# A change to a kernel

A Trainium2 kernel in raw Bass. Each change is traced through the code before it is run; then its result is given, and at the end why.

## The inputs

From the reference program:

~~~python
D_MODEL = 2048
BATCH = 1
SEQ = 256
DEPTH = 1
DEC_BATCH = 8
DEC_SEQ = 1
PAST_LEN = 2048
PAGE_SIZE = 128
GDN_HEADS = 8
GDN_DK = 128
GDN_DV = 128
GDN_CONV = 4
GDN_CHUNK = 64
GDN_QK = GDN_HEADS * GDN_DK
GDN_VW = GDN_HEADS * GDN_DV
CONV_CH = 2 * GDN_QK + GDN_VW
DWA_GROUPS = ((128, 1), (512, 4), (2048, 16))
N_DWA_GROUPS = 3
DWA_HEADS = 4
DWA_DH = 128
DWA_WIDTH = N_DWA_GROUPS * DWA_HEADS * DWA_DH
DWA_BLOCK = 128
ROPE_THETA = 10000.0
D_FF = 5632
N_MOD = 9
NORM_EPS = 1e-6
kernel_name = "hybrid_gdn_dilated_window_decoder_step"
F32 = jnp.float32
~~~

The reference program's inputs, by name, type and shape:

~~~text
x_prompt: float32 [1, 256, 2048]
x_sample: float32 [8, 1, 2048]
state_conv: float32 [1, 8, 3, 3072]
state_delta: float32 [1, 8, 8, 128, 128]
cache_kv_w128: float32 [1, 8, 128, 2, 4, 128]
cache_kv_w512: float32 [1, 8, 512, 2, 4, 128]
cache_kv_w2048: float32 [1, 8, 2048, 2, 4, 128]
c_prompt: float32 [1, 2048]
c_sample: float32 [8, 2048]
w_ada: float32 [1, 2048, 18432]
b_ada: float32 [1, 18432]
norm_ffn1: float32 [1, 2048]
w_ffn1_up: float32 [1, 2048, 11264]
w_ffn1_down: float32 [1, 5632, 2048]
norm_mix: float32 [1, 2048]
w_in: float32 [1, 2048, 12816]
conv_w: float32 [1, 4, 3072]
a_log: float32 [1, 8]
dt_bias: float32 [1, 8]
gdn_norm: float32 [1, 128]
w_proj_a: float32 [1, 1024, 2048]
w_proj_b: float32 [1, 512, 2048]
w_out: float32 [1, 2048, 2048]
norm_ffn2: float32 [1, 2048]
w_ffn2_up: float32 [1, 2048, 11264]
w_ffn2_down: float32 [1, 5632, 2048]
norm_final: float32 [2048]
~~~

## The kernel

This version passes the check below. Parts that the changes do not touch are left out, as marked.

~~~python
from contextlib import ExitStack
import numpy as np
import concourse.bass as bass
from concourse import mybir
F32 = mybir.dt.float32
F32R = mybir.dt.float32r
ALU = mybir.AluOpType
ACT = mybir.ActivationFunctionType
AX = mybir.AxisListType
P = 128
D = 2048
KD = D // P
# ... lines 13 to 18 stand in the diff
DOWN = HALF // 2
NMOD = 9
NADA = NMOD * KD
MW = 10
H = 8
CT = 3 * H
CW = 4
G = 3
S = 4
GS = G * S
# ... lines 29 to 39 left out
PANEL = KD * P
QT = 4
QR = P // QT
AG = 512
ATL = AG // P
RAW = 4
# ... lines 46 to 70 left out
    def slot(self, n):
        assert all(s % n == 0 for s, _ in self.terms)
        return self.base % n
# ... lines 74 to 90 left out
    body, runs = [0], m // AHEAD_RUN
# ... lines 92 to 99 left out
        after = k + 1
        while after < len(body) and body[after] is None:
            after += 1
        yield from ((None, at) for at in range(k + 1, after))
        yield body[k], k
        k = after
BLK = 4
NBLK = BLK * QT
# ... lines 108 to 169 left out
SH1, SC1, GT1, SHM, SCM, GTM, SH2, SC2, GT2 = (KD * i for i in range(NMOD))
T_FF1, T_OUT, T_FF2 = 0, 2 * KD, 3 * KD
PARK = 2
# ... lines 173 to 175 left out
    return sum(x is not None for x in body)
# ... lines 177 to 190 left out
    for body, rounds in plan:
# ... lines 192 to 210 left out
    sl, j = divmod(p, SLOT)
# ... lines 212 to 222 left out
def build(nc, t):
    ctx = ExitStack()
    with ctx:
        top = nc.sbuf_usable_end // 32 * 32
        cursor = [-(-nc.sbuf_base // 64) * 64]
        def place(name, shape, dt=F32, start=None, limit=top):
            if start is not None:
                cursor[0] = start
            offset = cursor[0]
            cursor[0] += -(-4 * int(np.prod(shape)) // 32) * 32
# ... lines 233 to 249 stand in the diff
        gain = place("gain", [KD, MW])
        gate = place("gate", [KD, MW])
        srt = place("srt", [NT])
        rs = place("rs", [NT])
        ys = place("ys", [KD, NS])
        smp = place("smp", [KD, NS])
        warm = place("warm", [1])
        pick = place("pick", [2, HG, QR])
        both = place("both", [HG, QR])
        hot = place("hot", [2 * QR - 1])
        arena = cursor[0]
# ... lines 261 to 284 stand in the diff
        oT = C[:, 2 * H:CT, :]
        oT_at = body + 4 * 2 * H * NT
        Z_at = cursor[0]
        Z = place("Z", [H, NT])
        gt_at = cursor[0]
        gt_hi = place("gt_hi", [KD, NT])
        St = place("St", [H, P])
        late = cursor[0]
# ... lines 293 to 336 left out
        cursor[0] = kdq_at + 4 * HB
# ... lines 338 to 355 left out
        assert cursor[0] <= small_at + 4 * (2 * KD * MW + 2 * NT + 2 * KD * NS)
        ks = place("ks", [G, NT], F32, body, oT_at)
# ... lines 358 to 363 left out
        ogr = place("ogr", [NT], F32, late)
        ogi = place("ogi", [NT])
        osq = place("osq", [H, NT])
# ... lines 367 to 373 stand in the diff
        sm_at = cursor[0]
        sm0 = place("sm0", [G, P])
        sm1 = place("sm1", [G, T])
        pT1 = place("pT1", [2 * G, P])
        awide = place("awide", [2, HG, P], F32, body, oT_at)
# ... lines 379 to 385 left out
        assert cursor[0] <= body + 4 * NT * (G + 6)
        ahi = place("ahi", [H, NT], F32R, Z_at)
        alo = place("alo", [H, NT], F32R, oT_at)
        bhi = place("bhi", [S, NT], F32R, sm_at)
        blo = place("blo", [S, NT], F32R, oB_at)
# ... lines 391 to 397 stand in the diff
        ones = con[:, C_ONE:C_ONE + P]
        eps = par[:, P_EPS:P_EPS + 1]
        acc = ctx.enter_context(nc.psum_tensor("acc", [P, BANKS, 512], F32))
        mp = ctx.enter_context(nc.psum_tensor("mp", [P, 4, 512], F32))
# ... lines 402 to 406 left out
        panel_loaded = [sem(f"panel_loaded{i}") for i in range(RAW)]
        slot_done = [sem(f"slot_done{i}") for i in range(RAW)]
        hi_done = sem("hi_done")
# ... lines 410 to 421 left out
        v_stored = sem("v_stored")
# ... lines 423 to 432 left out
        ada_taken = sem("ada_taken")
# ... lines 434 to 438 left out
        stash_loaded = sem("stash_loaded")
# ... lines 440 to 447 left out
        x_hi = sem("x_hi")
# ... lines 449 to 510 left out
        outer_used = sem("outer_used")
# ... lines 512 to 521 left out
        v_turned = sem("v_turned")
# ... lines 523 to 551 left out
            def link(self, ins):
                ins.then_inc(self.sem, 1)
                self.n += 1
                self.eng.wait_ge(self.sem, self.n)
        def wait_stored(eng, k):
            eng.wait_ge(state_stored[k], 16 * STORES.count(k))
# ... lines 558 to 562 left out
        def _(sp):
            def load(r, src, width=PANEL, first=False):
                if not first:
                    sp.wait_ge(slot_done[r.slot(RAW)], r.turn(RAW).val())
                sp.dma_start(raw[:, r.slot(RAW), 0:width], src).then_inc(panel_loaded[r.slot(RAW)], 16)
            for k in range(RAW):
                load(At(k), t["ada"][4 * ada_group(0) + k], first=True)
            def load_ada(r, g, p):
                if not whole(g):
                    load(r, t["ada"][4 * ada_group(g) + p])
                    return
                first = 4 * (g - g % ATL) + g % ATL
                sp.wait_ge(slot_done[r.slot(RAW)], r.turn(RAW).val())
                sp.dma_start(raw[:, r.slot(RAW), :].rearrange("p (c x) -> p c x", c=ATL),
                             t["ada"][first:first + 13:4, :, AG * p:AG * p + AG].rearrange("c p x -> p c x"))\
                  .then_inc(panel_loaded[r.slot(RAW)], 16)
            def load_early(k):
                load_ada(At(k), k // 4, k % 4)
            def load_block(b):
# ... lines 582 to 588 stand in the diff
                load_early(k)
                if k == AHEAD - 3:
                    load_block(0)
            load_block(1)
            for b in range(NBLK - 1):
                load_early(AHEAD + 2 * b)
                load_early(AHEAD + 2 * b + 1)
                if b + 2 < NBLK:
                    load_block(b + 2)
            def body_loads(body, r0, w, w0, g0, i, early=False):
                n, m = count(body), 0
                for k, x in enumerate(body):
                    if early and k <= PARK:
# ... lines 602 to 644 left out
            for k in range(KD // 2):
                r = r_pb(k)
                sp.wait_ge(slot_done[r.slot(RAW)], r.turn(RAW).val())
                sp.dma_start(raw[:, r.slot(RAW), 0:W_B].rearrange("p (k c) -> p k c", k=2),
                             t["wproj"][2 * k:2 * k + 2, :, W_A:PROJ * P].rearrange("k p c -> p k c"))\
                  .then_inc(panel_loaded[r.slot(RAW)], 16)
# ... lines 651 to 653 left out
            for part in range(4):
                sp.wait_ge(out_ready, (part + 1) * KD // 4)
                k = slice(part * KD // 4, (part + 1) * KD // 4)
                sp.dma_start(t["y"][:, k, :], out[:, k, :]).then_inc(y_stored, 16)
            sp.wait_ge(y_stored, 16 * 4)
            sp.wait_ge(stored, 16 * 3)
            for k in range(3):
                wait_stored(sp, k)
            sp.wait_ge(k_stored, 16 * S)
            sp.wait_ge(v_stored, 16 * S)
        @block.gpsimd
        def _(pool):
# ... lines 666 to 668 left out
            nc.gpsimd.memset(hot[:, QR - 1:QR], 1.0).then_inc(hot_ready, 1)
# ... lines 670 to 678 left out
            nc.gpsimd.tensor_tensor(both[:, :, :], pick[:, 0, :, :], pick[:, 1, :, :], ALU.add)\
              .then_inc(picks_ready, 1)
            pool.wait_ge(x_lo, N_FIRST)
# ... lines 682 to 690 stand in the diff
                load_stash(0, m)
            pool.wait_ge(x_lo, N_FIRST + KD + 1)
            pool.dma_start(spill, h[:, :, :]).then_inc(h_spilled, 16)
# ... lines 694 to 708 left out
            for sl in range(S):
# ... lines 710 to 713 left out
                pool.dma_start(t["v"].rearrange("p (g s) n -> p g s n", s=S)[:, :, sl, :], vs[:, :, :])\
                    .then_inc(v_stored, 16)
# ... lines 716 to 722 left out
        def _(act):
            ch = Chain(act, act_link)
            def split_hi(s, shift, width=PANEL):
                r = raw_place(s, shift)
                act.wait_ge(panel_loaded[r.slot(RAW)], (r.turn(RAW) + 1).val(16))
                act.wait_ge(panel_used, (s + (1 - SPLIT)).val())
                act.activation(whi[:, s.slot(SPLIT), 0:width], raw[:, r.slot(RAW), 0:width], ACT.Copy)\
                   .then_inc(hi_done, 1)
            def wide_copy(dst, n):
# ... lines 732 to 734 left out
                else:
                    act.wait_ge(slot_done[r.slot(RAW)], (r.turn(RAW) + 1).val())
                if n >= 2:
                    act.wait_ge(wide_folded, n - 1)
                act.activation(dst[:, n % 2, :, :], heads(3 * (n % 2)), ACT.Copy).then_inc(wide_copied, 1)
            def done(s):
                act.wait_ge(panel_used, (s + 1).val())
            def copy_rows(g, r):
                if not ends(g):
                    return
                act.wait_ge(slot_done[r.slot(RAW)], (r.turn(RAW) + 1).val())
                if g:
                    act.wait_ge(ada_folded, units(g))
                act.activation(arow[:, :], mp[:, 2, :], ACT.Copy).then_inc(ada_rows, 1)
            def root(n):
                act.wait_ge(square_summed, n)
                act.activation(srt[:, :], mp[:, 0, 0:NT], ACT.Sqrt, scale=1.0 / D, bias=eps)\
# ... lines 752 to 756 left out
            def norm_group(j):
                act.wait_ge(norm_ready, NB * j + 2)
                act.activation(xhi[:, 4 * j:4 * j + 4, T:NT], smp[:, 4 * j:4 * j + 4, :], ACT.Copy).then_inc(x_hi, 1)
                for q in range(4):
# ... lines 761 to 767 stand in the diff
                k = slice(stride * i + q, stride * i + q + 1) if isinstance(i, int) else bass.ds(i * stride + q, 1)
                act.activation(buf[:, q % 2:q % 2 + 1, :], h[:, k, :], ACT.Square).then_inc(square_ready, 1)
            def ready_root():
                act.activation(warm[:, :], par[:, P_EPS:P_EPS + 1], ACT.Sqrt)
            def park_high(r):
                act.wait_ge(panel_loaded[r.slot(RAW)], (r.turn(RAW) + 1).val(16))
                act.activation(park_hi[:, :], raw[:, r.slot(RAW), :], ACT.Copy).then_inc(park_hi_done, 1)
            def norm(n, shift):
# ... lines 776 to 778 left out
                act.wait_ge(norm_ready, q0 + 1)
                act.activation(xhi[:, :, T:NT], smp[:, :, :], ACT.Copy).then_inc(x_hi, 1)
# ... lines 781 to 787 stand in the diff
            def ffn(n, o, s0, r0, a0, plan, g0, last, begin=(0, 0, 0)):
                parked = n == 1 and o == 0
                for body, rounds, p, r, g in stretches(plan, begin):
                    per, raws = count(body), len(body)
                    def one_round(i):
                        def ahead(x):
                            if not parked:
# ... lines 795 to 797 left out
                        for u in range(per // 2):
                            s = At(s0 + held(2 * u)) if parked else seq(s0 + p + 2 * u, per, i)
# ... lines 800 to 818 left out
                shift = r0 + plan_end(plan, begin) - sd
# ... lines 820 to 846 left out
            act.activation(csl[:, :, :], cin[:, :, :], ACT.Silu).then_inc(cond_ready, 1)
            act.activation(warm[:, :], cin[:, 0, 0:1], ACT.Sqrt, scale=0.0)
# ... lines 849 to 854 left out
            def start_hi(s):
                if s >= NBLK:
                    split_hi(At(S_FF1 + s), At(r_start(s)))
                    return
# ... lines 859 to 865 stand in the diff
                if ph == 0:
                    done(At(S_FF1 + b))
                    for w in range(BLK):
                        part = part_u if w % 2 else part_g
                        act.activation(part[:, 2 * m + w // 2, :], acc[:, (a + w).slot(BANKS), 0:NT], ACT.Copy)\
                           .then_inc(acc_taken[(a + w).slot(BANKS)], 1)
                if ph == QT - 1:
                    for j in range(2 * m, 2 * m + 2):
                        wait_taken(act, a + 2 * (j % 2))
                        act.activation(sg[:, j % 2, :], part_g[:, j, :], ACT.Silu).then_inc(block_gate, 1)
                    for j in range(2 * m, 2 * m + 2):
                        act.wait_ge(block_hidden, j + 1)
                        act.activation(uhi[:, j, :], hf[:, j % 2, :], ACT.Copy).then_inc(hidden_hi, 1)
# ... lines 879 to 931 left out
            act.activation(gr[:, :], mp[:, 0, 0:NT], ACT.Sqrt, bias=eps).then_inc(row_root, 1)
            act.activation(one_l2[:, :], ident, ACT.Copy)
            act.wait_ge(row_inverse, 1)
            act.activation(ghi[:, :], gi[:, :], ACT.Copy).then_inc(row_hi, 1)
            split_hi(At(S_Z + 4), R1)
            wait_taken(act, At(A_BA))
            act.activation(w1[0:H, :], ba[0:H, :], ACT.Exp, scale=-1.0).then_inc(gate_exp, 1)
# ... lines 939 to 959 left out
            for g in range(NG):
# ... lines 961 to 965 left out
                act.activation(bD[:, :, :], bR[:, :, :], ACT.Exp, scale=-1.0).then_inc(decay_ready, 1)
# ... lines 967 to 970 left out
                act.activation(bAT[:, :, :], heads(1), ACT.Copy).then_inc(at_copied, 1)
                act.wait_ge(qkt_turned, g + 1)
                act.activation(bQT[:, :, :], heads(2), ACT.Copy).then_inc(qkt_copied, 1)
                split_hi(At(S_GATE + q + 2), r_gate(q + 2))
                take_gate(q)
                for lv in range(LEVELS):
                    act.wait_ge(p1_ready, g * LEVELS + lv + 1)
                    act.activation(bD[:, :, :], heads(0), ACT.Copy).then_inc(p1_copied, 1)
# ... lines 979 to 982 left out
                    if lv < LEVELS - 1:
                        act.wait_ge(x_turned, g * (LEVELS - 1) + lv + 1)
                        act.activation(bX[:, :, :], heads(1), ACT.Copy).then_inc(x_copied, 1)
                act.wait_ge(vnew_ready, g + 1)
                act.activation(bA[:, :, :], heads(0), ACT.Copy).then_inc(vnew_copied, 1)
# ... lines 988 to 1001 left out
            act.activation(krow[:, :], mp[:, 0, 0:P], ACT.Copy).then_inc(rows_copied, 1)
            act.wait_ge(rows_turned, 2)
            act.activation(drow[:, :], mp[:, 3, 0:P], ACT.Copy).then_inc(rows_copied, 1)
# ... lines 1005 to 1022 left out
            def swap(sl, j):
# ... lines 1024 to 1028 left out
                act.activation(rw[0:64, j % 2, :], acc[64:128, a.slot(BANKS), 0:NT], ACT.Copy)
                act.activation(rw[64:128, j % 2, :], acc[0:64, a.slot(BANKS), 0:NT], ACT.Copy)\
                   .then_inc(swap_ready, 1)
                ahead(p)
            def take_v(sl, g):
# ... lines 1034 to 1042 stand in the diff
                   .then_inc(acc_taken[a.slot(BANKS)], 1)
                wait_taken(act, a)
                act.sem_inc(v_ready, 1)
                ahead(p)
            def exp_scores(sl, b):
                x = sm1 if b else sm0
                act.wait_ge(max_ready, 2 * sl + b + 1)
                act.activation(x[:, :, :], x[:, :, :], ACT.Exp, scale=SCALE, bias=sml[:, b, 1:2],
# ... lines 1051 to 1053 left out
            def copy_probs(sl):
                act.wait_ge(pt_turned, 2 * sl + 1)
                act.activation(pT0[:, :, :], bank_tiles(0), ACT.Copy).then_inc(pt_copied, 1)
                act.wait_ge(pt_turned, 2 * sl + 2)
                act.activation(pT1[:, 0:G, :], bank_tiles(1), ACT.Copy)
                act.activation(pT1[:, G:2 * G, :], bank_tiles(2), ACT.Copy).then_inc(pt_copied, 1)
            def copy_vtok(sl):
                act.wait_ge(v_turned, 2 * sl + 1)
                act.activation(vtok[:, 0, :, :], bank_tiles(3), ACT.Copy).then_inc(v_copied, 1)
                act.wait_ge(v_turned, 2 * sl + 2)
                act.activation(vtok[:, 1, :, :], bank_tiles(0), ACT.Copy).then_inc(v_copied, 1)
# ... lines 1065 to 1068 left out
            for sl in range(S):
                for j in range(2 * G):
                    swap(sl, j)
                    if sl == 0 and j == 2:
# ... lines 1073 to 1076 left out
                        act.activation(ohi[:, :], ogi[:, :], ACT.Copy).then_inc(row_hi, 1)
# ... lines 1078 to 1081 left out
                    if sl == 1 and j == 3:
                        act.wait_ge(gated_done, H)
                        act.activation(ahi[:, :, :], oT[:, :, :], ACT.Copy).then_inc(a_hi, 1)
# ... lines 1085 to 1091 left out
            for k in range(KD):
                if k == KD - 1:
                    act.wait_ge(mixed, 1)
                    act.activation(bhi[:, :, :], oB[:, :, :], ACT.Copy).then_inc(mix_hi, 1)
# ... lines 1096 to 1112 left out
                if k == 10:
                    act.wait_ge(spt_turned, 1)
                    act.activation(sPT[:, :], mp[:, 0, 0:G * SB], ACT.Copy).then_inc(spt_copied, 1)
            for k in range(KD // 2):
# ... lines 1117 to 1122 left out
                act.activation(xhi[:, 2 * k:2 * k + 2, :], mgd[:, 2:4, :], ACT.Copy).then_inc(merged_hi, 1)
            ready_root()
            for x in range(KD):
# ... lines 1126 to 1128 left out
                if x == KD - 3:
                    act.wait_ge(v_stored, 16 * S)
# ... lines 1131 to 1139 left out
        def _(dve):
            ch = Chain(dve, dve_link)
            v = nc.vector
            def split_lo(s, shift, width=PANEL):
                r = raw_place(s, shift)
                dve.wait_ge(hi_done, (s + 1).val())
                v.tensor_tensor(wlo[:, s.slot(SPLIT), 0:width], raw[:, r.slot(RAW), 0:width],
                                whi[:, s.slot(SPLIT), 0:width].bitcast(F32), ALU.subtract)\
                 .then_inc(slot_done[r.slot(RAW)], 1)
            def done(s):
                dve.wait_ge(panel_used, (s + 1).val())
            def tiles(base, i, stride, n=1):
                return slice(base + i * stride, base + i * stride + n) if isinstance(i, int) \
                    else bass.ds(i * stride + base, n)
            def take_ada(g):
                if not ends(g):
                    return
                dve.wait_ge(ada_folded, units(g + 1))
                n = ATL if whole(g) else 1
                q = 4 * (ada_group(g) + 1 - n)
# ... lines 1160 to 1171 stand in the diff
                for k in range(BANKS):
                    wait_taken(dve, At(a_last - k))
# ... lines 1174 to 1180 stand in the diff
                ch.link(v.tensor_tensor(smp[:, b, :], smp[:, b, :], gain[:, b, 1:1 + NS], ALU.mult))
                def scaled(q):
                    k = 4 * j + q
                    if k >= 2:
                        dve.wait_ge(x_lo, NB * ((k - 2) // 4) + (k - 2) % 4 + 2)
                    v.scalar_tensor_tensor(t1[:, k % 2, :], h[:, k, 0:T], gain[:, k, 0:1], rs[:, 0:T],
                                           ALU.mult, ALU.mult).then_inc(norm_ready, 1)
# ... lines 1188 to 1194 stand in the diff
                 .then_inc(x_lo, 1)
                for q in range(4):
                    k = 4 * j + q
                    if q < 3:
# ... lines 1199 to 1223 stand in the diff
                        dve.wait_ge(x_lo, q0 + k)
                    v.scalar_tensor_tensor(t1[:, k % 2, :], h[:, k, 0:T], gain[:, k, 0:1], rs[:, 0:T],
                                           ALU.mult, ALU.mult).then_inc(norm_ready, 1)
# ... lines 1227 to 1229 left out
                dve.wait_ge(x_hi, q0 + 1)
                v.tensor_tensor(xlo[:, :, T:NT], smp[:, :, :], xhi[:, :, T:NT].bitcast(F32), ALU.subtract)\
                 .then_inc(x_lo, 1)
                for k in range(KD):
                    if k + 1 < KD:
# ... lines 1235 to 1247 stand in the diff
                b = slice(a.slot(BANKS), a.slot(BANKS) + 1)
                v.tensor_tensor(ys[:, m, :], acc[:, b, T:NT], gate[:, m, 1:1 + NS], ALU.mult)\
                 .then_inc(sample_gated, 1)
                gt = gate[:, m, 0:1]
                gt = gt.rearrange("p a b -> p (a b)")
                v.scalar_tensor_tensor(h[:, m, 0:T], acc[:, b, 0:T], gt, h[:, m, 0:T],
                                       ALU.mult, ALU.add).then_inc(acc_taken[a.slot(BANKS)], 1)
                dve.wait_ge(sample_gated, seq(t0 + m0 + 1, stride, i).val())
                v.tensor_tensor(h[:, m, T:NT], h[:, m, T:NT], ys[:, m, :], ALU.add).then_inc(h_tile, 1)
# ... lines 1257 to 1259 left out
            def add_square(buf, total, n, q, i, stride=4):
# ... lines 1261 to 1263 left out
                v.tensor_tensor(total[:, :], total[:, :], buf[:, b, :], ALU.add).then_inc(square_added, 1)
            def ffn(n, o, s0, r0, a0, plan, g0, last, gt, begin=(0, 0, 0)):
                parked = n == 1 and o == 0
                for body, rounds, p, r, g in stretches(plan, begin):
                    per, raws = count(body), len(body)
                    def one_round(i):
# ... lines 1270 to 1274 left out
                        for u in range(per // 2):
# ... lines 1276 to 1285 left out
                            dve.wait_ge(hidden_hi, seq((2 * n + o) * HALF + p // 2 + u + 1, per // 2, i).val())
                            j = tiles(p // 2 + u, i, per // 2)
                            v.tensor_tensor(ulo[:, j, :], hf[:, u % 2:u % 2 + 1, :], uhi[:, j, :].bitcast(F32),
                                            ALU.subtract).then_inc(hidden_lo, 1)
# ... lines 1290 to 1298 left out
                shift = r0 + plan_end(plan, begin) - sd
# ... lines 1300 to 1332 left out
            dve.wait_ge(ada_taken, 1)
            norm_group(0)
            def start_lo(s):
                if s >= NBLK:
# ... lines 1337 to 1343 stand in the diff
                a = At(A_BLK + BLK * b)
                if ph:
                    done(At(S_FF1 + b))
                    for w in (0, 2, 1, 3) if ph == QT - 1 else range(BLK):
                        part = (part_u if w % 2 else part_g)[:, 2 * m + w // 2, :]
                        v.tensor_tensor(part, acc[:, (a + w).slot(BANKS), 0:NT], part, ALU.add)\
                         .then_inc(acc_taken[(a + w).slot(BANKS)], 1)
            def block_hidden_tiles(m, a):
                for j in range(2 * m, 2 * m + 2):
                    wait_taken(dve, a + (2 * (j % 2) + 1))
                    dve.wait_ge(block_gate, j + 1)
                    v.tensor_tensor(hf[:, j % 2, :], sg[:, j % 2, :], part_u[:, j, :], ALU.mult)\
# ... lines 1356 to 1362 left out
            for b in range(NBLK):
# ... lines 1364 to 1367 left out
                if b % 2 == 0:
                    g = 2 + b // 2
                    if g % 2 and g < G_FIRST:
                        dve.wait_ge(ada_taken, g)
# ... lines 1372 to 1425 left out
            v.tensor_tensor(glo[:, :], gi[:, :], ghi[:, :].bitcast(F32), ALU.subtract).then_inc(row_lo, 1)
# ... lines 1427 to 1457 left out
            v.tensor_tensor(cR[:, :, :], cL[:, :, :], cG[:, :, :], ALU.subtract).then_inc(cum_diff, 1)
# ... lines 1459 to 1471 left out
            for g in range(NG):
# ... lines 1473 to 1510 left out
                for lv in range(LEVELS):
# ... lines 1512 to 1515 left out
                    if lv < LEVELS - 1:
                        v.tensor_tensor(bXT[:, :, :], bXT[:, :, :], heads(2), ALU.subtract).then_inc(xt_ready, 1)
# ... lines 1518 to 1552 left out
            def keep(j, half, last):
# ... lines 1554 to 1558 left out
                if last:
                    dve.wait_ge(state_kept, last)
                    dve.sem_inc(slot_done[r.slot(RAW)], 1)
# ... lines 1562 to 1626 left out
            def rope(sl, j):
                p, c = SLOT * sl + j, 2 * G * sl + j
                a = At(A_DWA + p)
                dst = (qs if j < G else ks)[:, j % G, :]
# ... lines 1631 to 1638 left out
                v.tensor_tensor(dst, rc[:, j % 2, :], rw2[:, j % 2, :], ALU.add).then_inc(rope_ready, 1)
# ... lines 1640 to 1672 left out
            for sl in range(S):
                for j in range(2 * G):
                    rope(sl, j)
                    if sl == 0 and j == 2:
# ... lines 1677 to 1679 left out
                        v.tensor_tensor(olo[:, :], ogi[:, :], ohi[:, :].bitcast(F32), ALU.subtract).then_inc(row_lo, 1)
# ... lines 1681 to 1697 left out
            def mix():
# ... lines 1699 to 1703 left out
                v.tensor_tensor(oB[:, :, T:NT].rearrange("p h b -> p b h"),
                                sa[:, 1, :].rearrange("p (b h) -> p b h", b=NS),
                                mp[:, 2, 0:SB].rearrange("p (b h) -> p b h", b=NS), ALU.add).then_inc(mixed, 1)
            def mix_low():
                dve.wait_ge(mixed, 1)
                dve.wait_ge(mix_hi, 1)
                v.tensor_tensor(blo[:, :, :], oB[:, :, :], bhi[:, :, :].bitcast(F32), ALU.subtract).then_inc(mix_lo, 1)
# ... lines 1711 to 1741 left out
            def merge_lo(k):
                dve.wait_ge(merged_ready, k + 1)
                dve.wait_ge(merged_hi, k + 1)
                v.tensor_tensor(xlo[:, 2 * k:2 * k + 2, :], mgd[:, 2:4, :], xhi[:, 2 * k:2 * k + 2, :].bitcast(F32),
                                ALU.subtract).then_inc(merged_lo, 1)
# ... lines 1747 to 1793 left out
        def _(pe):
# ... lines 1795 to 1799 left out
            def panel(s, shift, sums, aside=(None, None)):
                r = raw_place(s, shift)
                b = s.slot(SPLIT)
                pe.wait_ge(hi_done, (s + 1).val())
# ... lines 1804 to 1812 left out
                pe.wait_ge(slot_done[r.slot(RAW)], (r.turn(RAW) + 1).val())
# ... lines 1814 to 1820 left out
            def trio(s, r, a, ready, n):
                last = s + 1
                for j in range(PARK + 1):
                    fresh(a + j)
                pe.wait_ge(park_hi_done, n)
                pe.wait_ge(slot_done[r.slot(RAW)], (r.turn(RAW) + 1).val())
                pe.wait_ge(hi_done, (last + 1).val())
                pe.wait_ge(slot_done[(r + 1).slot(RAW)], ((r + 1).turn(RAW) + 1).val())
                b, c = s.slot(SPLIT), last.slot(SPLIT)
                for k in range(KD):
                    xh, xl = xs[k]
# ... lines 1832 to 1838 stand in the diff
                    if ends:
                        ins.then_inc(panel_used, 1)
                    mm(to(a + 1), whi[:, c, w], xh, start=k == 0, stop=False)
                    mm(to(a + 1), whi[:, c, w], xl, start=False, stop=False)
                pe.wait_ge(slot_done[(r + 2).slot(RAW)], ((r + 2).turn(RAW) + 1).val())
                for k in range(KD):
                    ins = mm(to(a + 1), wlo[:, c, k * P:(k + 1) * P], xs[k][0], start=False, stop=k == KD - 1)
                ins.then_inc(panel_used, 1)
            def walk(s, r, a, made, ready):
                b = s.slot(SPLIT)
                fresh(a)
                pe.wait_ge(hi_done, (s + 1).val())
                for ks in (range(KD - 2), range(KD - 2, KD)):
# ... lines 1852 to 1857 left out
                    if ks[0] == 0:
                        pe.wait_ge(slot_done[r.slot(RAW)], (r.turn(RAW) + 1).val())
# ... lines 1860 to 1862 left out
            def wide_sums(r, n, cols):
                pe.wait_ge(panel_loaded[r.slot(RAW)], (r.turn(RAW) + 1).val(16))
# ... lines 1865 to 1874 left out
            def ada(p, g, r):
                pe.wait_ge(panel_loaded[r.slot(RAW)], (r.turn(RAW) + 1).val(16))
# ... lines 1877 to 1883 left out
                last.then_inc(slot_done[r.slot(RAW)], 1)
            def fold(g):
# ... lines 1886 to 1888 left out
                if g:
                    pe.wait_ge(ada_taken, units(g))
# ... lines 1891 to 1901 left out
            def panels(body, s0, r0, a0, g0, i, begun=None, parked=False):
                m, n, closed = 0, count(body), []
                for x, k in worked(body):
                    if x is None:
                        ada(m % 4, g0 + m // 4, At(r0 + k))
                        m += 1
                        if m % 4 == 0:
                            closed.append(g0 + m // 4 - 1)
# ... lines 1910 to 1912 left out
                    elif parked and x > PARK:
                        full(At(s0 + held(x)), At(r0 + k), At(a0 + x), xs)
                    elif not (begun and x <= (PARK if parked else 1)):
                        full(seq(s0 + x, n, i), seq(r0 + k, len(body), i), seq(a0 + x, n, i), xs)
                    for g in closed:
# ... lines 1918 to 1928 stand in the diff
                def begun():
                    seam_ada(n, range(1, 4))
                    trio(At(s0), At(r), At(a0), ready, n + 1)
                return begun
            def ffn(n, o, s0, r0, a0, plan, g0, begun=None, begin=(0, 0, 0)):
# ... lines 1934 to 1939 left out
                pe.wait_ge(hidden_lo, (2 * n + o) * HALF + DOWN)
                sd, ad = s0 + UP - (begun is not None), a0 + UP
                shift = r0 + plan_end(plan, begin) - sd
                def down(i):
                    for q in range(4):
# ... lines 1945 to 1947 left out
                        if q == 0:
                            pe.wait_ge(hidden_lo, (2 * n + o + 1) * HALF)
# ... lines 1950 to 1956 left out
            def block(b, g=None, between=None):
                ph = b // BLK
                s, a, c = At(S_FF1 + b), At(A_BLK + BLK * b), At(S_FF1 + b).slot(SPLIT)
                pe.wait_ge(hi_done, (s + 1).val())
                def high(w, k, part):
# ... lines 1962 to 2023 left out
            pe.wait_ge(ada_taken, units(G_DWA))
# ... lines 2025 to 2056 left out
            def gate_sixths():
                for q in range(2 * KD):
# ... lines 2059 to 2061 left out
                    pe.wait_ge(hi_done, (s + 1).val())
# ... lines 2063 to 2067 left out
                    pe.wait_ge(slot_done[r.slot(RAW)], (r.turn(RAW) + 1).val())
# ... lines 2069 to 2199 left out
            def v_turn(sl):
                for b in range(2):
                    if b == 0:
                        pe.wait_ge(v_ready, G * (sl + 1))
                        pe.wait_ge(ada_taken, units(G_DWA + sl + 1))
                    for g in range(G):
                        last = turn(mp[:, 0 if b else 3, g * P:(g + 1) * P], vs[:, g, b * P:(b + 1) * P])
                    last.then_inc(v_turned, 1)
# ... lines 2208 to 2287 left out
            def cache(j):
                r = r_cache(j)
                cols = snq[:, j // 2, :] if j < N_CACHE // 2 else sPT[:, (j // 2 - G) * SB:(j // 2 - G + 1) * SB]
                wide_sums(r, N_STATE + j, cols).then_inc(slot_done[r.slot(RAW)], 1)
# ... lines 2292 to 2373 left out
def kernel(**inputs):
# ... lines 2375 to 2397 left out
    at = np.cumsum([0, CT * P, H * P, H, H, GS * P, GS * P, GS * P, D, D])
    part = [w_in[:, at[i]:at[i + 1]] for i in range(9)]
# ... lines 2400 to 2454 left out
~~~

## The check

Each version is built for the chip and then run in the instruction-level simulator with its race detector on. The run must end, and the outputs must be finite and agree with the reference within bounds. A version can fail by a data race, a semaphore race, a deadlock, NaN or inf, wrong values, a read of memory that it has not written, or a refusal by the build. The simulator fills memory that was never written with NaN and refuses most reads of bytes that still belong to an earlier tile.

## Change 1, to the kernel above

~~~diff
--- before.py
+++ after.py
@@ -13,6 +13,7 @@
 T = 256
 NS = 8
 NT = T + NS
+TP = 288
 FF = 5632
 KF = FF // P
 HALF = KF // 2
@@ -233,17 +234,18 @@
             assert cursor[0] <= limit, (name, cursor[0], limit)
             return nc.alloc_sbuf_tensor_at(name, [P, *shape], dt, offset=offset)
         raw = place("raw", [RAW, PANEL])
+        whi_at = cursor[0]
         whi = place("whi", [SPLIT, PANEL], F32R)
         wlo = place("wlo", [SPLIT, PANEL], F32R)
+        h_at = cursor[0]
         h = place("h", [KD, NT])
-        xhi_at = cursor[0]
-        xhi = place("xhi", [KD, NT], F32R)
-        xlo = place("xlo", [KD, NT], F32R)
-        stash = [[place(f"stash0{m}", [PANEL], F32, xhi_at + 4 * (m // 2 * KD * NT + m % 2 * PANEL),
-                        xhi_at + 8 * KD * NT)
-                  for m in range(4)]]
-        cursor[0] = xhi_at + 8 * KD * NT
-        mod = place("mod", [NADA, MW])
+        xhi_at = cursor[0] + 64
+        assert whi_at % 128 == 0 and xhi_at % 128 == 64
+        x_tiles = [place("xhi", [KD, TP], F32R, xhi_at), place("xlo", [KD, TP], F32R)]
+        xhi, xlo = (x[:, :, 0:NT] for x in x_tiles)
+        x_spare = [place(f"x_spare{b}", [KD, TP], F32, xhi_at + 4 * KD * TP * b) for b in range(2)]
+        mods = [place(f"mod{m}", [KD, MW]) for m in range(NMOD - 4)]
+        mods += [x[:, :, c:c + MW] for x in x_spare for c in (NT, NT + MW)]
         par = place("par", [PAR_W])
         con = place("con", [CONST_W])
         small_at = cursor[0]
@@ -261,24 +263,31 @@
         csl = place("csl", [KD, QR], F32, arena)
         arow = place("arow", [AG])
         body = cursor[0]
-        uhi = place("uhi", [HALF, NT], F32R, body)
-        ulo = place("ulo", [HALF, NT], F32R)
-        u_at = cursor[0] - 4 * 2 * HALF * NT
-        part_g = place("part_g", [NBLK // 2, NT], F32, u_at + 4 * NBLK // 2 * NT)
-        part_u = place("part_u", [NBLK // 2, NT], F32, u_at + 4 * (HALF + NBLK // 2) * NT)
-        sg = place("sg", [2, NT], F32, u_at + 4 * 2 * HALF * NT)
+        ulo_at = body + 4 * HALF * TP + 128
+        u_end = ulo_at + 4 * (HALF * TP - (TP - NT))
+        assert body % 128 == 64
+        uhi = place("uhi", [HALF, TP], F32R, body)[:, :, 0:NT]
+        ulo = place("ulo", [HALF, TP], F32R, ulo_at)[:, :, 0:NT]
+        blk, parts = [], []
+        for name, first, end in (("g", body, ulo_at), ("u", ulo_at, u_end)):
+            blk.append(place(f"blk_{name}", [PANEL], F32, end - 4 * PANEL, end))
+            part_at = end - 4 * PANEL - 4 * NBLK // 2 * NT
+            assert part_at >= first + 4 * (NBLK // 2 - 1) * TP
+            parts.append(place(f"part_{name}", [NBLK // 2, NT], F32, part_at, end))
+        part_g, part_u = parts
+        sg_at = u_end
+        sg = place("sg", [2, NT], F32, sg_at)
         hf = place("hf", [2, NT])
+        sq_at = cursor[0]
         sq = place("sq", [2, NT])
         t1_at = cursor[0]
         t1 = place("t1", [2, T])
         sacc = place("sacc", [NT])
-        blk_at = cursor[0]
-        blk = place("blk", [2, PANEL])
-        park_hi = place("park_hi", [PANEL], F32R, blk_at, blk_at + 4 * PANEL)
-        park_lo = place("park_lo", [PANEL], F32R, blk_at + 4 * PANEL, blk_at + 8 * PANEL)
+        park_hi = place("park_hi", [PANEL], F32R)
+        park_lo = [place("park_lo1", [PANEL // 2], F32R)]
+        park_lo.insert(0, place("park_lo0", [PANEL // 2], F32R, sg_at, sq_at))
         cin = place("cin", [KD, QR], F32, t1_at)
         out = place("out", [KD, NT], F32, body)
-        h_at = xhi_at - 4 * KD * NT
         gt_lo = place("gt_lo", [KD, NT], F32, h_at, xhi_at)
         gq = place("gq", [2 * H, NT], F32, h_at, xhi_at)
         C = place("C", [CT, NT], F32, body)
@@ -367,7 +376,7 @@
         ohi = place("ohi", [NT], F32R)
         olo = place("olo", [NT], F32R)
         one_o = place("one_o", [P], F32R)
-        vs = place("vs", [G, NT], F32, late)
+        vs = place("vs", [G, NT], F32, late - 448)
         vtok = place("vtok", [2, G, P])
         oB_at = cursor[0]
         oB = place("oB", [S, NT])
@@ -391,7 +400,12 @@
         mgd = place("mgd", [4, NT], F32, body + 4 * NT * (G + 6), oT_at)
         sqo = place("sqo", [2, NT], F32, body)
         sacco = place("sacco", [NT])
-        stash.append([place(f"stash1{m}", [PANEL], F32, oT_at + 4 * m * PANEL, gt_at + 4 * KD * NT) for m in range(4)])
+        stash = [[x_spare[m // 2][:, KD // 2 * (m % 2):KD // 2 * (m % 2 + 1), 0:T] for m in range(4)],
+                 [place(f"stash1{m}", [PANEL // T, T], F32, oT_at + 4 * m * PANEL, gt_at + 4 * KD * NT)
+                  for m in range(4)]]
+        def mod(q, n):
+            m, k = divmod(q, KD)
+            return mods[m][:, k:k + n, :]
         def gates(q, n=1):
             return gt_lo[:, q:q + n, :] if q < KD else gt_hi[:, q - KD:q - KD + n, :]
         ident = con[:, C_ID:C_ID + P]
@@ -582,7 +596,7 @@
                 ph, m = divmod(b, BLK)
                 if b >= 2:
                     sp.wait_ge(block_lo, b - 1)
-                sp.dma_start(blk[:, b % 2, :].rearrange("p (k c) -> p k c", k=BLK),
+                sp.dma_start(blk[b % 2][:, :].rearrange("p (k c) -> p k c", k=BLK),
                              t["up1"][BLK * m:BLK * m + BLK, :, AG * ph:AG * ph + AG].rearrange("k p c -> p k c"))\
                   .then_inc(block_loaded[b % 2], 16)
             for k in range(RAW, AHEAD):
@@ -682,9 +696,11 @@
             pool.dma_start(con[:, C_INCL:C_SEL], t["con"][:, C_INCL:C_SEL]).then_inc(masks_loaded, 16)
             def load_stash(n, m):
                 first = 4 * G_SEAM[n]
-                pool.dma_start(stash[n][m][:, :].rearrange("p (c x) -> p c x", c=ATL),
-                               t["ada"][first:first + 13:4, :, AG * m:AG * m + AG].rearrange("c p x -> p c x"))\
-                    .then_inc(stash_loaded, 16)
+                for b in range(AG // T):
+                    at = AG * m + T * b
+                    pool.dma_start(stash[n][m][:, ATL * b:ATL * (b + 1), :],
+                                   t["ada"][first:first + 13:4, :, at:at + T].rearrange("c p x -> p c x"))\
+                        .then_inc(stash_loaded, 16)
             assert all(whole(g) and g % ATL == 0 for g in G_SEAM)
             for m in range(4):
                 pool.wait_ge(panel_used, S_FF1 + FF_HALF + UP + 6 * m)
@@ -761,7 +777,7 @@
                     k = 4 * j + q
                     act.wait_ge(norm_ready, NB * j + q + 2)
                     act.activation(xhi[:, k, 0:T], t1[:, k % 2, :], ACT.Identity,
-                                   bias=mod[:, SH1 + k, 0:1]).then_inc(x_hi, 1)
+                                   bias=mod(SH1 + k, 1)[:, 0, 0:1]).then_inc(x_hi, 1)
             def tile_square(buf, n, t0, q, i, stride=4):
                 act.wait_ge(h_tile, seq(t0 + q + 1, stride, i).val())
                 act.wait_ge(square_added, seq((KD + 2) * n + 2 + q, stride, i).val())
@@ -781,7 +797,7 @@
                 for k in range(KD):
                     act.wait_ge(norm_ready, q0 + k + 2)
                     act.activation(xhi[:, k, 0:T], t1[:, k % 2, :], ACT.Identity,
-                                   bias=mod[:, shift + k, 0:1]).then_inc(x_hi, 1)
+                                   bias=mod(shift + k, 1)[:, 0, 0:1]).then_inc(x_hi, 1)
             def tiles(base, i, stride):
                 return slice(base + i * stride, base + i * stride + 1) if isinstance(i, int) \
                     else bass.ds(i * stride + base, 1)
@@ -859,7 +875,7 @@
                 act.wait_ge(block_loaded[s % 2], 16 * (s // 2 + 1))
                 if s >= 2:
                     act.wait_ge(panel_used, s - 1)
-                act.activation(whi[:, s % 2, :], blk[:, s % 2, :], ACT.Copy).then_inc(hi_done, 1)
+                act.activation(whi[:, s % 2, :], blk[s % 2][:, :], ACT.Copy).then_inc(hi_done, 1)
             def block_taken(b):
                 ph, m = divmod(b, BLK)
                 a = At(A_BLK + BLK * b)
@@ -1034,9 +1050,12 @@
                 p = SLOT * sl + 2 * G + g
                 a = At(A_DWA + p)
                 done(At(S_DWA + p))
-                if sl and g == 0:
-                    act.wait_ge(v_stored, 16 * sl)
-                    act.wait_ge(v_turned, 2 * sl)
+                if g == 0:
+                    if sl:
+                        act.wait_ge(v_stored, 16 * sl)
+                        act.wait_ge(v_turned, 2 * sl)
+                    else:
+                        wait_stored(act, 2)
                 act.activation(svn[:, g, :].rearrange("p (b h) -> p b h", b=NS)[:, :, sl],
                                acc[:, a.slot(BANKS), T:NT], ACT.Copy)
                 act.activation(vs[:, g, :], acc[:, a.slot(BANKS), 0:NT], ACT.Copy)\
@@ -1160,12 +1179,12 @@
                 bias = par[:, P_BADA + q:P_BADA + q + ATL * n].unsqueeze(2).to_broadcast([P, ATL * n, MW])
                 turned = mp[:, 3, :].rearrange("p (t c m) -> p t c m", t=ATL, c=QT)[:, :, :, 0:MW]
                 if whole(g):
-                    v.tensor_tensor(mod[:, q:q + ATL * n, :].rearrange("p (c t) m -> p c t m", t=ATL),
+                    v.tensor_tensor(mod(q, ATL * n).rearrange("p (c t) m -> p c t m", t=ATL),
                                     turned.rearrange("p t c m -> p c t m"),
                                     bias.rearrange("p (c t) m -> p c t m", t=ATL), ALU.add).then_inc(ada_taken, 1)
                     return
-                ch.link(v.tensor_reduce(mod[:, q:q + ATL, :], turned.rearrange("p t c m -> p t m c"), AX.X, ALU.add))
-                v.tensor_tensor(mod[:, q:q + ATL, :], mod[:, q:q + ATL, :], bias, ALU.add).then_inc(ada_taken, 1)
+                ch.link(v.tensor_reduce(mod(q, ATL), turned.rearrange("p t c m -> p t m c"), AX.X, ALU.add))
+                v.tensor_tensor(mod(q, ATL), mod(q, ATL), bias, ALU.add).then_inc(ada_taken, 1)
             for k in range(BANKS):
                 dve.sem_inc(acc_taken[k], 1)
             def own_taken(a_last):
@@ -1174,7 +1193,7 @@
             def norm_group(j):
                 b = slice(4 * j, 4 * j + 4)
                 g = par[:, P_GAIN + 4 * j:P_GAIN + 4 * j + 4].unsqueeze(2).to_broadcast([P, 4, MW])
-                v.scalar_tensor_tensor(gain[:, b, :], mod[:, SC1 + 4 * j:SC1 + 4 * j + 4, :], 1.0, g,
+                v.scalar_tensor_tensor(gain[:, b, :], mod(SC1 + 4 * j, 4), 1.0, g,
                                        ALU.add, ALU.mult)
                 ch.link(v.tensor_tensor(smp[:, b, :], h[:, b, T:NT],
                                         rs[:, T:NT].unsqueeze(1).to_broadcast([P, 4, NS]), ALU.mult))
@@ -1188,7 +1207,7 @@
                 scaled(0)
                 take_ada(2 * j + 1)
                 dve.wait_ge(ada_taken, 2 * j + 2)
-                v.tensor_tensor(smp[:, b, :], smp[:, b, :], mod[:, SH1 + 4 * j:SH1 + 4 * j + 4, 1:1 + NS], ALU.add)\
+                v.tensor_tensor(smp[:, b, :], smp[:, b, :], mod(SH1 + 4 * j, 4)[:, :, 1:1 + NS], ALU.add)\
                  .then_inc(norm_ready, 1)
                 dve.wait_ge(x_hi, NB * j + 1)
                 v.tensor_tensor(xlo[:, b, T:NT], smp[:, b, :], xhi[:, b, T:NT].bitcast(F32), ALU.subtract)\
@@ -1199,25 +1218,27 @@
                         scaled(q + 1)
                     dve.wait_ge(norm_ready, NB * j + q + 2)
                     dve.wait_ge(x_hi, NB * j + q + 2)
-                    v.scalar_tensor_tensor(xlo[:, k, 0:T], t1[:, k % 2, :], mod[:, SH1 + k, 0:1],
+                    v.scalar_tensor_tensor(xlo[:, k, 0:T], t1[:, k % 2, :], mod(SH1 + k, 1)[:, 0, 0:1],
                                            xhi[:, k, 0:T].bitcast(F32), ALU.add, ALU.subtract)\
                      .then_inc(x_lo, 1)
             def park_low(r, n):
                 dve.wait_ge(park_hi_done, n)
-                v.tensor_tensor(park_lo[:, :], raw[:, r.slot(RAW), :], park_hi[:, :].bitcast(F32), ALU.subtract)\
-                 .then_inc(slot_done[r.slot(RAW)], 1)
+                for b, low in enumerate(park_lo):
+                    w = slice(PANEL // 2 * b, PANEL // 2 * (b + 1))
+                    last = v.tensor_tensor(low[:, :], raw[:, r.slot(RAW), w], park_hi[:, w].bitcast(F32), ALU.subtract)
+                last.then_inc(slot_done[r.slot(RAW)], 1)
             def norm(n, shift, scale, s, r):
                 q0 = N_FIRST + (n - 1) * (KD + 1)
                 dve.wait_ge(ada_taken, units((G_FIRST, G_N1, G_N2)[n]))
                 g = par[:, P_GAIN + n * KD:P_GAIN + (n + 1) * KD].unsqueeze(2).to_broadcast([P, KD, MW])
-                ch.link(v.scalar_tensor_tensor(gain[:, :, :], mod[:, scale:scale + KD, :], 1.0, g,
+                ch.link(v.scalar_tensor_tensor(gain[:, :, :], mod(scale, KD), 1.0, g,
                                                ALU.add, ALU.mult))
                 ch.link(v.tensor_tensor(smp[:, :, :], h[:, :, T:NT], gain[:, :, 1:1 + NS], ALU.mult))
                 dve.wait_ge(root_ready, n + 1)
                 ch.link(v.reciprocal(rs[:, :], srt[:, :]))
                 ch.link(v.tensor_tensor(smp[:, :, :], smp[:, :, :],
                                         rs[:, T:NT].unsqueeze(1).to_broadcast([P, KD, NS]), ALU.mult))
-                v.tensor_tensor(smp[:, :, :], smp[:, :, :], mod[:, shift:shift + KD, 1:1 + NS], ALU.add)\
+                v.tensor_tensor(smp[:, :, :], smp[:, :, :], mod(shift, KD)[:, :, 1:1 + NS], ALU.add)\
                  .then_inc(norm_ready, 1)
                 def scaled(k):
                     if k >= 2:
@@ -1235,13 +1256,13 @@
                         scaled(k + 1)
                     dve.wait_ge(norm_ready, q0 + k + 2)
                     dve.wait_ge(x_hi, q0 + k + 2)
-                    v.scalar_tensor_tensor(xlo[:, k, 0:T], t1[:, k % 2, :], mod[:, shift + k, 0:1],
+                    v.scalar_tensor_tensor(xlo[:, k, 0:T], t1[:, k % 2, :], mod(shift + k, 1)[:, 0, 0:1],
                                            xhi[:, k, 0:T].bitcast(F32), ALU.add, ALU.subtract)\
                      .then_inc(x_lo, 1)
                 split_lo(s, r)
             def set_gate(part, factor, groups=G_ALL):
                 dve.wait_ge(ada_taken, units(groups))
-                ch.link(v.tensor_scalar(gate[:, :, :], mod[:, part:part + KD, :], factor, None, ALU.mult))
+                ch.link(v.tensor_scalar(gate[:, :, :], mod(part, KD), factor, None, ALU.mult))
             def take_sublayer(s, a, m0, i, stride, t0):
                 done(s)
                 m = tiles(m0, i, stride)
@@ -1337,7 +1358,7 @@
                     split_lo(At(S_FF1 + s), At(r_start(s)))
                     return
                 dve.wait_ge(hi_done, s + 1)
-                v.tensor_tensor(wlo[:, s % 2, :], blk[:, s % 2, :], whi[:, s % 2, :].bitcast(F32), ALU.subtract)\
+                v.tensor_tensor(wlo[:, s % 2, :], blk[s % 2][:, :], whi[:, s % 2, :].bitcast(F32), ALU.subtract)\
                  .then_inc(block_lo, 1)
             def block_taken(b):
                 ph, m = divmod(b, BLK)
@@ -1832,7 +1853,8 @@
                     w = slice(k * P, (k + 1) * P)
                     ends = k == KD - 1
                     pe.wait_ge(x_lo, ready(k))
-                    for dst, high, low in ((a + PARK, park_hi[:, w], park_lo[:, w]), (a, whi[:, b, w], wlo[:, b, w])):
+                    parked = park_lo[k // (KD // 2)][:, k % (KD // 2) * P:(k % (KD // 2) + 1) * P]
+                    for dst, high, low in ((a + PARK, park_hi[:, w], parked), (a, whi[:, b, w], wlo[:, b, w])):
                         mm(to(dst), high, xh, start=k == 0, stop=False)
                         mm(to(dst), high, xl, start=False, stop=False)
                         ins = mm(to(dst), low, xh, start=False, stop=ends)
@@ -1918,11 +1940,11 @@
                         fold(g)
                     closed = []
             def seam_ada(n, ms):
-                pe.wait_ge(stash_loaded, 64 * (n + 1))
+                pe.wait_ge(stash_loaded, 64 * AG // T * (n + 1))
                 pe.wait_ge(ada_rows, units(G_SEAM[n]))
                 for m in ms:
                     for j in range(QT):
-                        last = mm(mp[QR * j:QR * (j + 1), 2, :], csl[:, m, :], stash[n][m][:, j * AG:(j + 1) * AG],
+                        last = mm(mp[QR * j:QR * (j + 1), 2, :], csl[:, m, :], stash[n][m][:, j:j + ATL + 1:ATL, :],
                                   start=m == 0, stop=False)
                     last.then_inc(stash_used, 1)
             def walked(s0, a0, r, ready, n):
~~~

### Trace

1. Diff, in order:
- `TP = 288` added.
- `xhi`/`xlo` become 264-column views of 288-column tiles at `xhi_at = cursor + 64`. `mods` has five tiles of its own and four in the spare columns.
- `uhi`/`ulo` get pitch TP. `blk` and `part_*` move inside them, `sg` to `u_end`, and `park_lo` splits in two.
- `vs` moves to `late - 448`. Stash tiles become [8, 256] and `mod` a function.
- `load_blk`, `start_hi` and `start_lo` index `blk[b]`.
- `load_stash` issues two DMAs per m.
- `take_v` gains `wait_stored(act, 2)`.
- `park_low` is two ops with one increment, and `trio` picks a half.
- `seam_ada` waits for `64 * AG // T * (n + 1)` and reads a stepped slice.

2. X area in bytes. `h` is 16·264·4 = 16896, a multiple of 128, so `h_at` aligned to 128 gives `xhi_at % 128 == 64`. Each tile is 16·288·4 = 18432. Spare columns are 264..273 and 274..283, both below 288. Growth is 64 + 2·(18432−16896) + 3200 − 5760 = 576. The start value of `whi_at` and the sizes before `body` are left out, so both alignment asserts rest on unseen numbers.

3. Does `mod(q, n)` ever straddle two parts? `divmod(q, 16)`: single tiles use n = 1; `norm_group` uses SC1 + 4j and 4, so k = 0, 4, 8, 12; `norm` and `set_gate` start at multiples of 16 with n = 16. A whole group uses 16 tiles from `q = 4*(ada_group(g)-3)`; the seam assert and the load's `g - g % ATL` place such groups on fours, so q is a multiple of 16. No cut slice.

4. Can X writes destroy the modulations in spare columns? Writers shown use `0:T`, `T:NT`, or the view cut at 264. Stash 0 uses `0:T`. `mods[5..8]` use 264..283. Disjoint bytes; the modulations are written by `take_ada` before the same `ada_taken` waits as before.

5. Stash count. `AG // T` = 2, four m, 16 each: 128 per n. The wait is ((64·512)//256)·(n+1) = 128 and 256, so it needs every DMA. Placement: b = 0 fills tiles 0..3 (c = 0..3), b = 1 tiles 4..7. The read for j is `j:j+5:4`: j = 0 gives 0 and 4; j = 3 gives 3 and 7, stop 8 in bounds. These are columns 0..255 and 256..511 of chunk j, 512 in all, one bank. The moving operand has two free dims of fp32, which access patterns express; `mm`'s body is left out.

6. Are stash 0 bytes overwritten too soon by the norm? Formerly m = 0 covered tiles 0 to 7.75 and m = 1 the next 7.75. Now m = 0 is tiles 0..7, m = 1 tiles 8..15, and likewise in `xlo`. Each tile now depends on no later m than before, and the sample columns on none. The existing waits are not weakened.

7. U area from `body`. `uhi` has 22·1152 = 25344 bytes; `ulo_at` = 25472; `u_end` = 25472 + 25248 = 50720. The last used element of `ulo` is 21·288+264 = 6312 floats = 25248, so `sg` touches only padding. `blk_g` is 17280..25472, `part_g` 8832..17280. In the other half, relative to `ulo_at`, `part_u` is 8608..17056 and `blk_u` 17056..25248. Both `>= 8064` asserts hold.

8. Does a hidden write hit live partial sums? `uhi[7]` is 8064..9120 and touches `part_g[0]`. That tile is last read at m = 0; `uhi[7]` comes at m = 3 behind `block_hidden >= 8`, which the vector engine posts after its earlier work. `ulo[7]` touches `part_u[0]`, read by the vector queue at m = 0, and its write too comes behind `block_hidden >= 8`. Tiles 8..14 come after the blocks. `uhi[15]` starts at 17280, exactly `blk_g`; all 16 blocks have been split by then. For `blk_u`, the low split waits `hi_done`, so the scalar read precedes the vector write of `ulo`.

9. `park_lo0` is 50720..54816 and fits in `sg`+`hf` (4224 bytes). At parking, could the scalar engine still read `hf`? The vector op making `ulo` waits for `hidden_hi`, so that read precedes it. In ffn 1, could `sg` overwrite parked data? `trio` reads half 0 for k = 0..7 and posts `panel_used` after panel a's k = 15; the Silu needs that finished sum, and MATMULs complete in order according to the Trainium skill's TensorE page. Ordered.

10. `park_low`: halves 0:1024 and 1024:2048, increment on the second. The Trainium skill's PSUM page calls the VectorE queue strict FIFO, and the increment sits on the later engine instruction. `trio` selects `park_lo[k//8]`, slice `k%8*P`: k = 7 ends at 1024, k = 8 starts half 1 at 0. Correct.

11. `late`: C 25344, Z 8448, `gt_hi` 16896, St 4096 give St = 50688..54784, `late` = 54784. `park_lo0` overlaps St. Formerly `sq` and `t1` lay there, live in the same norm. The first St write is left out; it belongs to the recurrence, which follows the projection that `trio` begins.

12. `vs` is now 54336..57504, so head 7 of St is overwritten. The added `wait_stored(act, 2)` stands ahead of both scalar copies at slot 0. Whether index 2 is St's store, and whether `STORES.count(2)` stores are all issued by then, stands in lines left out. The printed SP waits name three such semaphores, so index 2 exists. Later slots keep `v_stored` and `v_turned`.

13. `vtok` moves to 57504..60576, `oB` to 60576..64800, `sm0` to 64800..66336. The newly covered bytes of `sm0` are in `osq[7]`, consumed before `ohi`, which `sm0` already overlapped. At the second seam `park_lo0` meets `vs` at 54336..54816; the scalar engine waits `v_stored` 16·S at `x == KD - 3`. `park_low` follows `park_hi_done`; the exact place is left out. Moved `sq` now overlaps `vs`, but `sqo` and `sacco` exist for the out-projection squares.

14. Space: `pT1` ended at 72928 and now ends at 72480 with `body` 576 higher, net 128 more. The parking area ends at 72448, formerly 72288. The limit is unseen.

15. Weighing: counts, slices and overlaps close on printed lines. The riskiest access is `vs` over St's last head, closed by `wait_stored(act, 2)` if index 2 is St's store. No printed line yields a fault, so a pass is forecast, with a race at that place the main alternative.

Verdict before the run: it passes the check (chance of passing: 74 in 100).

### Result

The version passed the check. It also gave the right result on a Trainium2 chip.

## Why change 1 passed

A near version failed with a data race:

~~~text
RaceCondition: Single-core race (core 0)
WRITE(vs_170) without proper synchronization with prior op READ(tbuf7_152) that updates state_stored2 to 32, but this WRITE only waited on state_stored2 >= 0. The prior op is SDMA packets on SWDGE queue 0 (qPoolDynamic) engines 0,1,2,3,4,5,6,7,8,9,10,11,12,13,14,15 (#23 on engine 0).
Prior Instruction I-1477 :  PL DMACopy wait:S[outer_used]>=16 out=[dt.float32@out_delta_s_set+787456:[[2048, 128], [1, 1024]]] in=[dt.float32@tbuf7_152_set:[[1024, 128], [1, 1024]]] queue=qPoolDynamic mode=Copy oob_is_err=True cce_op=AluOpType.bypass single_packet=False ant_dge_precooked=False  update:S[state_stored2]+=16
[cut]
~~~

From that version to this one:

~~~diff
--- before.py
+++ after.py
@@ -1051,7 +1051,10 @@
                 a = At(A_DWA + p)
                 done(At(S_DWA + p))
-                if sl and g == 0:
-                    act.wait_ge(v_stored, 16 * sl)
-                    act.wait_ge(v_turned, 2 * sl)
+                if g == 0:
+                    if sl:
+                        act.wait_ge(v_stored, 16 * sl)
+                        act.wait_ge(v_turned, 2 * sl)
+                    else:
+                        wait_stored(act, 2)
                 act.activation(svn[:, g, :].rearrange("p (b h) -> p b h", b=NS)[:, :, sl],
                                acc[:, a.slot(BANKS), T:NT], ACT.Copy)
~~~

The easiest place to break is the new start of `vs`, `late - 448`. From `body`, `St` ends at 54784 and `vs` now begins at 54336, so 448 bytes per partition reach into state storage. The state leaves by a Pool-queue DMA, while `vs` is written by the scalar engine. In `take_v`, `v_stored` and `v_turned` are waited for only at later slots, so they do not order slot 0's write after the state's store.

The near version shows the gap. Its WRITE to `vs_170` "only waited on state_stored2 >= 0", while I-1477, the DMA that reads `tbuf7_152` into `out_delta_s`, brings `state_stored2` to 32. Its source has 1024 floats per partition, 4096 bytes, the size of `St`. The declaration of `tbuf7` is left out, so its identity with `St`'s bytes is likely, not printed.

The differing lines add `wait_stored(act, 2)` at `g == 0` of slot 0, ahead of both scalar copies. It waits for `16 * STORES.count(2)`, and the passing run shows that this covers the store. In the kernel before the change, `vs` started at `late`, just past `St`.

The deciding rule is that an engine may overwrite a DMA's source only when it is ordered after that DMA's completion, as by a wait on its completion semaphore. The message applies it, and the DMA skill page gives that semaphore as the ordering available.

The trace in hindsight. The forecast was right. Step 12 decided it: it found `vs` at 54336..57504 over the last head of `St` and named the added wait. It left open whether index 2 is the state store; the message and the pass settle that the wait on `state_stored2` orders it, though `STORES` stays unprinted.

Step 1 is false in "`load_blk`": the function is `load_block`. The other numbers recount correctly, among them 576, 50720, 54784, 66336, 72480 and 72448.

Steps 2 and 14 left the alignment and the limit to unseen numbers, step 3 leaned partly on the unprinted `ada_group`, step 11 on the unprinted first `St` write, and step 13 on the unprinted place of `park_low`. The pass settles these for this build.

To carry over. When a buffer is moved down over bytes that an outgoing DMA still reads, check that the engine making the first write is ordered after that DMA's completion, for example by a wait on its full count, directly or through another engine, including on the first slot, where reuse waits are often skipped.
